# A change to a kernel

A Trainium2 kernel in Tile. Each change is traced through the code before it is run; then its result is given, and at the end why.

## The inputs

From the reference program:

~~~python
D_MODEL = 1024
BATCH = 1
SEQ = 512
DEPTH = 2
EXPAND = 2
D_INNER = EXPAND * D_MODEL
D_POOL = D_INNER // 2
D_SB = D_INNER - D_POOL
POOL_WINDOWS = (2, 4, 8, 16)
N_POOL_GROUPS = len(POOL_WINDOWS)
POOL_GROUP = D_POOL // N_POOL_GROUPS
SB_HEAD_DIM = 64
SB_HEADS = D_SB // SB_HEAD_DIM
SB_BLOCK = 128
CONV_WIDTH = 3
D_CONV = D_INNER
D_IN_EVEN = D_POOL + 3 * D_SB + D_INNER
D_IN_ODD = 3 * D_CONV + D_INNER
N_EVEN = (DEPTH + 1) // 2
N_ODD = DEPTH // 2
EPS = 1e-6
kernel_name = "hybrid_pool_stickbreak_shortconv_adaln"
_drawn_inputs = setup_inputs
def setup_inputs(seed: int = 0) -> dict:
    key = jax.random.key(seed)
    ks = jax.random.split(key, 16)
    f32 = jnp.float32
    D = D_MODEL
    nrm = lambda k, shp, sc: jax.random.normal(k, shp, f32) * sc
    return {
        "x": nrm(ks[0], (BATCH, SEQ, D), 1.0),
        "c": nrm(ks[1], (BATCH, D), 1.0),
        "norm_g": 1.0 + nrm(ks[2], (DEPTH, D), 0.02),
        "ada_w": nrm(ks[3], (DEPTH, D, 3 * D), 0.1 * D ** -0.5),
        "ada_b": nrm(ks[4], (DEPTH, 3 * D), 0.01),
        "even_w_in": nrm(ks[5], (N_EVEN, D, D_IN_EVEN), D ** -0.5),
        "pool_w": nrm(ks[6], (N_EVEN, N_POOL_GROUPS, POOL_GROUP, POOL_GROUP), POOL_GROUP ** -0.5),
        "pool_scale": 1.0 + nrm(ks[7], (N_EVEN, D_POOL), 0.02),
        "even_w_out": nrm(ks[8], (N_EVEN, D_INNER, D), D_INNER ** -0.5),
        "odd_w_in": nrm(ks[9], (N_ODD, D, D_IN_ODD), D ** -0.5),
        "conv_w": nrm(ks[10], (N_ODD, CONV_WIDTH, D_CONV), CONV_WIDTH ** -0.5),
        "conv_b": nrm(ks[11], (N_ODD, D_CONV), 0.01),
        "odd_w_out": nrm(ks[12], (N_ODD, D_INNER, D), D_INNER ** -0.5),
        "final_g": 1.0 + nrm(ks[13], (D,), 0.02),
    }
def setup_inputs(seed=0):
    import zlib
    import numpy as np
    out = dict(_drawn_inputs(seed))
    spreads = {}
    factors = {'ada_b': 2.971, 'pool_scale': 19.607, 'conv_b': 25.831, 'final_g': 7.533}
    for name, (base, spread) in spreads.items():
        noise = np.random.default_rng([zlib.crc32(name.encode()), seed]).standard_normal(out[name].shape)
        drawn = base * np.exp(spread * noise) if base else spread * noise
        out[name] = __import__('jax').numpy.asarray(drawn.astype(out[name].dtype))
    for name, factor in factors.items():
        out[name] = (out[name] * factor).astype(out[name].dtype)
    return out
~~~

## The kernel

This version passes the check below. Lines that stand in the diff are not repeated here, as marked.

~~~python
from contextlib import ExitStack
import concourse.bass as bass
import concourse.tile as tile
from concourse import mybir
from concourse.masks import make_identity
F32 = mybir.dt.float32
F32R = mybir.dt.float32r
AF = mybir.ActivationFunctionType
ALU = mybir.AluOpType
PSUM = bass.MemoryType.PSUM
PE = mybir.EngineType.PE
P = 128
S = 512
D = 1024
KT = D // P
EPS = 1e-6
WINDOWS = (2, 4, 8, 16)
PAD = 16
C_G = 0
C_B = 16
C_PS = 64
C_CW = 72
C_CB = 120
C_FG = 136
C_INV = 144
N_CST = 208
class Trunk:
    def __init__(self, ctx, tc, io):
        self.tc, self.nc, self.io = tc, tc.nc, io
        pool = lambda name, bufs, **kw: ctx.enter_context(tc.tile_pool(name=name, bufs=bufs, **kw))
        self.c1 = pool("c1", 1)
        self.wp = pool("wp", 2)
        self.yp = pool("yp", 9)
        self.ap = pool("ap", 1)
        self.tp = pool("tp", 2)
        self.pm = pool("pm", 3, space=PSUM)
        self.pz = pool("pz", 5, space=PSUM)
        self.units = []
        self.loaded = 0
        self.split_done = 0
# ... lines 41 to 83 stand in the diff
        if part == 1:
            nc.vector.scalar_tensor_tensor(
                col, col, 1.0, self.cst[:, C_G + layer * 8 + kt : C_G + layer * 8 + kt + 1], ALU.add, ALU.mult
# ... lines 87 to 119 stand in the diff
            self.hl[kt][:, sl], t[:, :n], m, self.hh[kt][:, sl].bitcast(F32), ALU.add, ALU.subtract
        )
    def mm3(self, ps, wh, wl, xh, xl, first, last):
        mm = self.nc.tensor.matmul
        mm(ps, wh, xh, start=first, stop=False)
        mm(ps, wh, xl, start=False, stop=False)
        mm(ps, wl, xh, start=False, stop=last)
    def mtile(self):
        wh, wl = self.next_unit()
        ps = self.pm.tile([P, S], F32, tag="m", name="m")
        for k in range(KT):
            c = slice(k * P, (k + 1) * P)
            self.mm3(ps, wh[:, c], wl[:, c], self.hh[k], self.hl[k], k == 0, k == KT - 1)
        return ps
    def ytile(self):
        return (
            self.yp.tile([P, S], F32R, tag="yh", name="yh"),
            self.yp.tile([P, S], F32R, tag="yl", name="yl"),
        )
    def silu_ps(self, ps, tag):
        sg = self.t512(tag)
# ... lines 141 to 157 stand in the diff
        ap = self.ap
        if which == "q":
            qe = ap.tile([P, S], F32R, tag="qe", name="qe")
            qo = ap.tile([P, S], F32R, tag="qo", name="qo")
            nc.scalar.copy(out=qe[lo_half], in_=ps[lo_half])
            nc.scalar.copy(out=qo[hi_half], in_=ps[hi_half])
            nc.vector.tensor_tensor(out=qe[hi_half], in0=ps[lo_half], in1=qe[lo_half].bitcast(F32), op=ALU.subtract)
            nc.vector.tensor_tensor(out=qo[lo_half], in0=ps[hi_half], in1=qo[hi_half].bitcast(F32), op=ALU.subtract)
            self.q = (qe, qo)
        else:
            ks = []
            for own, oth, s in ((lo_half, hi_half, "e"), (hi_half, lo_half, "o")):
                kh = ap.tile([P, S], F32R, tag="kh" + s, name="kh" + s)
                kl = ap.tile([P, S], F32R, tag="kl" + s, name="kl" + s)
                nc.scalar.copy(out=kh[own], in_=ps[own])
                nc.scalar.copy(out=kh[oth], in_=ps[own])
                nc.vector.tensor_tensor(out=kl[own], in0=ps[own], in1=kh[own].bitcast(F32), op=ALU.subtract)
                nc.vector.tensor_tensor(out=kl[oth], in0=ps[own], in1=kh[own].bitcast(F32), op=ALU.subtract)
                ks.append((kh, kl))
            self.k = ks
    ZOFF = {3: 0, 2: 512, 0: 896, 1: 1024}
    TOFF = {0: 0, 1: 512, 3: 896, 2: 1024}
    def attn_z(self, par):
        nc = self.nc
        q = self.q[par]
        kh, kl = self.k[par]
        sw = self.ap.tile([P, 1280], F32, tag="s", name="s", bufs=2)
        fw = self.ap.tile([P, 1281], F32, tag="f", name="f", bufs=2)
        nc.gpsimd.memset(fw[:, 1280:1281], 1.0)
        for blocks in ((3,), (2, 0), (1,)):
            ps = self.pz.tile([P, S], F32, tag="z", name="z")
            o0 = self.ZOFF[blocks[0]]
            for i in blocks:
                n = (i + 1) * P
                o = self.ZOFF[i] - o0
                qs = q[:, i * P : (i + 1) * P]
                nc.tensor.matmul(ps[:, o : o + n], qs, kh[:, :n], start=True, stop=False)
                nc.tensor.matmul(ps[:, o : o + n], qs, kl[:, :n], start=False, stop=True)
            w = sum((i + 1) * P for i in blocks)
            nc.scalar.activation(fw[:, o0 : o0 + w], ps[:, :w], AF.Sigmoid, scale=-0.125)
            nc.scalar.activation(sw[:, o0 : o0 + w], ps[:, :w], AF.Sigmoid, scale=0.125)
            for i in blocks:
                n = (i + 1) * P
                o = self.ZOFF[i]
                d = slice(o + i * P, o + n)
                for t, fill in ((fw, 1.0), (sw, 0.0)):
                    nc.gpsimd.affine_select(
                        out=t[:, d], in_=t[:, d], pattern=[[-1, P]], compare_op=ALU.is_gt,
                        fill=fill, base=0, channel_multiplier=1,
                    )
                r = fw[:, o : o + n][:, ::-1]
                nc.vector.tensor_tensor_scan(r, r, r, 1.0, ALU.mult, ALU.bypass)
        nc.vector.tensor_tensor(out=sw, in0=sw, in1=fw[:, 1:1281], op=ALU.mult)
        return sw
    def attn_t(self, sw):
        nc = self.nc
        ah = self.ap.tile([P, 1280], F32R, tag="ah", name="ah")
        al = self.ap.tile([P, 1280], F32R, tag="al", name="al")
        for cols in ((0,), (1, 3), (2,)):
            ps = self.pz.tile([P, S], F32, tag="z", name="z")
            o0 = self.TOFF[cols[0]]
            for kb in cols:
                for i in range(kb, 4):
                    so = self.ZOFF[i] + kb * P
                    do = self.TOFF[kb] + (i - kb) * P - o0
                    nc.tensor.transpose(ps[:, do : do + P], sw[:, so : so + P], self.ident)
            w = sum((4 - kb) * P for kb in cols)
            self.hilo(ah[:, o0 : o0 + w], al[:, o0 : o0 + w], ps[:, :w])
        return ah, al
    def attn_av(self, head, a):
        vs = self.vs
        ps = self.pm.tile([P, S], F32, tag="m", name="av")
        c = (head % 8) * P
        for n, t in enumerate(a):
            for kb in range(4):
                o = self.TOFF[kb]
                w = (4 - kb) * P
                self.nc.tensor.matmul(
                    ps[:, kb * P :], vs[:, kb, c : c + P], t[:, o : o + w],
                    start=(n == 0 and kb == 0), stop=(n == 1 and kb == 3),
                )
        return ps
    def av_post(self, par, ps, yt):
        nc = self.nc
        own = slice(0, 64) if par == 0 else slice(64, 128)
        oth = slice(64, 128) if par == 0 else slice(0, 64)
        nc.scalar.copy(out=yt[own], in_=ps[oth])
        nc.vector.tensor_tensor(out=yt[own], in0=ps[own], in1=yt[own], op=ALU.add)
    def v_post(self, ps, tb):
        nc = self.nc
        d = self.vs[:, tb].rearrange("p (g c) -> p g c", c=256)
        sp = ps.rearrange("p (g c) -> p g c", c=128)
        nc.scalar.copy(out=d[:, :, 0:64], in_=sp[:, :, 0:64])
        nc.scalar.copy(out=d[:, :, 192:256], in_=sp[:, :, 64:128])
        nc.vector.tensor_tensor(
            out=d[:, :, 64:128], in0=sp[:, :, 0:64], in1=d[:, :, 0:64].bitcast(F32), op=ALU.subtract
        )
        nc.vector.tensor_tensor(
            out=d[:, :, 128:192], in0=sp[:, :, 64:128], in1=d[:, :, 192:256].bitcast(F32), op=ALU.subtract
        )
    def pool_u(self, ps, j):
        nc = self.nc
        w = WINDOWS[j // 2]
        N = S + PAD
        u = self.t512("u", N, 1)
        nc.gpsimd.memset(u[:, :PAD], 0.0)
        nc.scalar.copy(out=u[:, PAD:], in_=ps)
        s, sh, n = u, 1, 0
        while sh < w:
            nx = self.t512("u%d" % (n % 2), N, 1)
            lo = 2 * sh - 1
            nc.gpsimd.tensor_tensor(out=nx[:, lo:], in0=s[:, lo:], in1=s[:, lo - sh : N - sh], op=ALU.add)
            s, sh, n = nx, sh * 2, n + 1
        p = self.t512("t2")
        nc.vector.scalar_tensor_tensor(p, s[:, PAD:], 1.0 / w, u[:, PAD:], ALU.mult, ALU.subtract)
        inv = self.cst[:, C_INV : C_INV + w]
        nc.vector.tensor_tensor(out=s[:, PAD : PAD + w], in0=s[:, PAD : PAD + w], in1=inv, op=ALU.mult)
        nc.vector.tensor_tensor(out=p[:, :w], in0=s[:, PAD : PAD + w], in1=u[:, PAD : PAD + w], op=ALU.subtract)
        h, l = self.ytile()
        self.hilo(h, l, p)
        return h, l
# ... lines 279 to 287 stand in the diff
            t = self.t512("t")
            j = 2 * g + m
            nc.vector.scalar_tensor_tensor(
                t, ps, self.cst[:, C_PS + j : C_PS + j + 1], sgs[m], ALU.mult, ALU.mult
            )
            y = self.ytile()
# ... lines 294 to 373 stand in the diff
                self.mm3v(pv[tb], self.hh[k][:, c], self.hl[k][:, c], wh[:, :512], wl[:, :512], f, l)
            for i in range(3):
                c = slice(512 + i * P, 512 + (i + 1) * P)
                self.mm3(pq[i], wh[:, c], wl[:, c], self.hh[k], self.hl[k], f, l)
        self.qk_post(pq[0], "q")
        self.qk_post(pq[1], "k")
# ... lines 380 to 386 stand in the diff
            st["a"] = self.attn_t(st.pop(("s", p, par)))
        def av(p, par):
            if par == 0:
                st["yt"] = self.t512("yt", bufs=1)
            aps = self.attn_av(2 * p + par, st["a"])
            self.av_post(par, aps, st["yt"])
            if par == 1:
                t = self.t512("t")
                nc.vector.tensor_tensor(out=t, in0=st["yt"], in1=sga.pop(p), op=ALU.mult)
                ya[p] = self.ytile()
# ... lines 397 to 440 stand in the diff
                        wc = slice(kk * 512, (kk + 1) * 512)
                        for tb in range(4):
                            c = slice(tb * P, (tb + 1) * P)
                            self.mm3v(
                                pv[tb], self.hh[k][:, c], self.hl[k][:, c], wh[:, wc], wl[:, wc], k == 0, k == KT - 1
                            )
# ... lines 447 to 481 stand in the diff
            acc = self.t512("t2")
            wc = lambda i: self.cst[:, C_CW + i * 16 + j : C_CW + i * 16 + j + 1]
            nc.vector.tensor_scalar(
                acc, cu[:, PAD:], wc(2), self.cst[:, C_CB + j : C_CB + j + 1], ALU.mult, ALU.add
            )
# ... lines 487 to 515 stand in the diff
    col = lambda a, n: a.reshape(n, P).T
    mt = lambda w, n: w.reshape(KT, P, n, P).transpose(2, 1, 0, 3).reshape(n, P, KT * P)
    a = {}
    a["x"] = f("x")[0].T.reshape(KT, P, S)
    a["c"] = f("c")
    a["ada"] = f("ada_w").transpose(0, 2, 1).reshape(2, 24, P, D)
    w0 = f("even_w_in")[0]
    v = w0[:, 3072:4096]
    sel = np.concatenate([w0[:, :3072], w0[:, 4096:]], axis=1)
    a["w0m"] = mt(sel, 40)
    a["w0s"] = np.concatenate(
        [v[:, :512], w0[:, 1024:1152], w0[:, 2048:2176], w0[:, 5120:5248]], axis=1
    ).reshape(KT, P, 896)
# ... lines 529 to 535 stand in the diff
    a["w1o"] = wo(f("odd_w_out")[0]).reshape(8, P, 2, 1024).transpose(0, 2, 1, 3)
    inv = np.broadcast_to((1.0 / np.arange(1, 17)).astype(np.float32), (P, 16))
    pad = np.zeros((P, N_CST - C_INV - 16), np.float32)
    a["cst"] = np.concatenate(
        [
            col(f("norm_g"), 16), col(f("ada_b"), 48), col(f("pool_scale"), 8), col(f("conv_w"), 48),
            col(f("conv_b"), 16), col(f("final_g"), 8), inv, pad,
        ],
        axis=1,
    )
    return {k: np.ascontiguousarray(t) for k, t in a.items()}
def kernel(**inputs):
# ... lines 548 to 564 stand in the diff
~~~

## The check

Each version is built for the chip and then run in the instruction-level simulator with its race detector on. The run must end, and the outputs must be finite and agree with the reference within bounds. A version can fail by a data race, a semaphore race, a deadlock, NaN or inf, wrong values, a read of memory that it has not written, or a refusal by the build. The simulator fills memory that was never written with NaN and refuses most reads of bytes that still belong to an earlier tile. Tile gives a tile its slot at its first write; tiles of one tag take their slots in the order in which the code first writes them, while other ready work may be reordered; a deadlock over slots is found when the kernel is built.

## Change 1, to the kernel above

~~~diff
--- before.py
+++ after.py
@@ -41,43 +41,48 @@
         self.used = 0
     def t512(self, tag, n=S, bufs=2):
         return self.tp.tile([P, n], F32, tag=tag, name=tag, bufs=bufs)
-    def hilo(self, hi, lo, src, bias=None):
+    def hilo(self, hi, lo, src, eng=None):
         self.nc.scalar.copy(out=hi, in_=src)
-        self.nc.vector.tensor_tensor(out=lo, in0=src, in1=hi.bitcast(F32), op=ALU.subtract)
-    def add_unit(self, src, cols):
-        self.units.append([src, cols, None, None, None])
+        (eng or self.nc.vector).tensor_tensor(out=lo, in0=src, in1=hi.bitcast(F32), op=ALU.subtract)
+    def add_unit(self, src, cols=1024, lo_eng=None):
+        self.units.append(dict(src=src, cols=cols, lo_eng=lo_eng, dst=None))
         return len(self.units) - 1
     def load_upto(self, n):
         while self.loaded < min(n, len(self.units)):
             u = self.units[self.loaded]
-            raw = self.wp.tile([P, 1024], F32, tag="raw", name="raw", bufs=3)
-            self.nc.sync.dma_start(raw[:, : u[1]], u[0])
-            u[2] = raw
+            u["raw"] = self.wp.tile([P, 1024], F32, tag="raw", name="raw", bufs=3)
+            self.nc.sync.dma_start(u["raw"][:, : u["cols"]], u["src"])
             self.loaded += 1
     def split_upto(self, n):
         while self.split_done < min(n, len(self.units)):
             self.load_upto(self.split_done + 1)
             u = self.units[self.split_done]
-            hi = self.wp.tile([P, 1024], F32R, tag="whi", name="whi")
-            lo = self.wp.tile([P, 1024], F32R, tag="wlo", name="wlo")
-            c = u[1]
-            self.hilo(hi[:, :c], lo[:, :c], u[2][:, :c])
-            u[3], u[4] = hi, lo
+            c = u["cols"]
+            if u["dst"] is None:
+                hi = self.wp.tile([P, 1024], F32R, tag="whi", name="whi", bufs=3)
+                lo = self.wp.tile([P, 1024], F32R, tag="wlo", name="wlo", bufs=3)
+            else:
+                hi, lo = u["dst"]
+            with self.tc.high_priority(offset=200):
+                self.hilo(hi[:, :c], lo[:, :c], u["raw"][:, :c], u["lo_eng"])
+            u["w"] = (hi, lo)
             self.split_done += 1
-    def next_unit(self):
+    def next_unit(self, ahead=2):
         i = self.used
         self.split_upto(i + 1)
         self.load_upto(i + 3)
-        self.split_upto(i + 2)
+        self.split_upto(i + 1 + ahead)
+        self.load_upto(i + 4)
         self.used += 1
-        return self.units[i][3], self.units[i][4]
-    def ada_tile(self, layer, part, kt):
-        nc = self.nc
-        j = part * KT + kt
-        raw = self.wp.tile([P, 1024], F32, tag="raw", name="araw", bufs=3)
-        nc.sync.dma_start(raw, self.io["ada"][layer, j])
-        col = self.ada[:, layer * 24 + j : layer * 24 + j + 1]
-        b = C_B + layer * 24 + j
+        return self.units[i]["w"]
+    def ada_load(self, layer, part, kt):
+        raw = self.wp.tile([P, 1024], F32, tag="araw", name="araw", bufs=3)
+        self.nc.sync.dma_start(raw, self.io["ada"][layer, part * KT + kt])
+        return raw
+    def ada_dot(self, layer, part, kt, raw):
+        nc = self.nc
+        col = self.adacol(layer, part, kt)
+        b = C_B + layer * 24 + part * KT + kt
         nc.vector.tensor_tensor_reduce(
             raw, raw, self.cbc, 1.0, self.cst[:, b : b + 1], ALU.mult, ALU.add, col
         )
@@ -87,33 +92,41 @@
             )
         elif part == 2:
             nc.vector.tensor_scalar_add(col, col, 1.0)
+    def ada_next(self, n):
+        for _ in range(min(n, len(self.ada_rest))):
+            a = self.ada_rest.pop(0)
+            self.ada_dot(*a, self.ada_load(*a))
     def adacol(self, layer, part, kt):
         i = layer * 24 + part * KT + kt
         return self.ada[:, i : i + 1]
-    def sumsq(self, ps, kt, sl, first, last):
+    def square(self, kt, sl, out=None):
+        sq = self.t512("t") if out is None else out
         n = sl.stop - sl.start
-        sq = self.t512("t")
         self.nc.scalar.activation(sq[:, :n], self.x[kt][:, sl], AF.Square)
-        self.nc.tensor.matmul(ps[:, :n], self.ones, sq[:, :n], start=first, stop=last)
-    def rstd(self, ps, n):
-        nc = self.nc
-        v = self.t512("t")
-        nc.vector.tensor_scalar(v[:, :n], ps[:, :n], 1.0 / D, EPS, ALU.mult, ALU.add)
-        r = self.t512("t2")
-        nc.vector.reciprocal(r[:, :n], v[:, :n])
-        s = self.t512("rstd", bufs=1)
-        nc.scalar.activation(s[:, :n], r[:, :n], AF.Sqrt)
-        nc.vector.scalar_tensor_tensor(r[:, :n], s[:, :n], -0.5, s[:, :n], ALU.mult, ALU.mult)
-        nc.vector.tensor_tensor(out=r[:, :n], in0=r[:, :n], in1=v[:, :n], op=ALU.mult)
-        nc.vector.scalar_tensor_tensor(s[:, :n], r[:, :n], 1.5, s[:, :n], ALU.add, ALU.mult)
-        return s
+        return sq
+    def colsum(self, ps, t, first, last):
+        self.nc.tensor.matmul(ps, self.ones, t, start=first, stop=last)
+    def rstd(self, ps, sl):
+        nc = self.nc
+        n = sl.stop - sl.start
+        y = self.rs[:, sl]
+        nc.scalar.activation(y, ps, AF.Abs_reciprocal_sqrt, bias=self.eps, scale=1.0 / D)
+        v = self.t512("t")[:, :n]
+        nc.vector.tensor_scalar(v, ps, 1.0 / D, EPS, ALU.mult, ALU.add)
+        r = self.t512("t2")[:, :n]
+        nc.vector.scalar_tensor_tensor(r, y, -0.5, y, ALU.mult, ALU.mult)
+        nc.vector.tensor_tensor(out=r, in0=r, in1=v, op=ALU.mult)
+        nc.vector.scalar_tensor_tensor(y, r, 1.5, y, ALU.add, ALU.mult)
+        return y
+    def preload_rsqrt(self, after):
+        self.nc.scalar.activation(self.junk, after, AF.Abs_reciprocal_sqrt, bias=self.eps, scale=0.0)
     def make_h(self, layer, kt, rstd, sl):
         nc = self.nc
         n = sl.stop - sl.start
         t = self.t512("t")
         m = self.adacol(layer, 0, kt)
         nc.vector.scalar_tensor_tensor(
-            t[:, :n], self.x[kt][:, sl], self.adacol(layer, 1, kt), rstd[:, :n], ALU.mult, ALU.mult
+            t[:, :n], self.x[kt][:, sl], self.adacol(layer, 1, kt), rstd, ALU.mult, ALU.mult
         )
         nc.scalar.activation(self.hh[kt][:, sl], t[:, :n], AF.Identity, bias=m)
         nc.vector.scalar_tensor_tensor(
@@ -141,17 +154,82 @@
         self.nc.scalar.activation(sg, ps, AF.Sigmoid)
         self.nc.vector.tensor_tensor(out=sg, in0=sg, in1=ps, op=ALU.mult)
         return sg
-    def outproj(self, layer, ys, mts):
-        for mt in mts:
-            wh, wl = self.next_unit()
-            ps = self.pm.tile([P, S], F32, tag="m", name="m")
-            n = len(ys)
-            for k, (yh, yl) in enumerate(ys):
-                c = slice(k * P, (k + 1) * P)
-                self.mm3(ps, wh[:, c], wl[:, c], yh, yl, k == 0, k == n - 1)
-            self.nc.vector.scalar_tensor_tensor(
-                self.x[mt], ps, self.adacol(layer, 2, mt), self.x[mt], ALU.mult, ALU.add
-            )
+    def out_mm(self, ps, w, ys, ks, sl=slice(0, S), n=8):
+        wh, wl = w
+        for k in ks:
+            c = slice(k * P, (k + 1) * P)
+            yh, yl = ys[k]
+            self.mm3(ps[:, sl], wh[:, c], wl[:, c], yh[:, sl], yl[:, sl], k == 0, k == n - 1)
+    def x_add(self, layer, mt, ps, sl=slice(0, S)):
+        x = self.x[mt][:, sl]
+        self.nc.vector.scalar_tensor_tensor(x, ps[:, sl], self.adacol(layer, 2, mt), x, ALU.mult, ALU.add)
+    def mbank(self):
+        return self.pm.tile([P, S], F32, tag="m", name="m")
+    def zbank(self):
+        return self.pz.tile([P, S], F32, tag="z", name="zb")
+    def outproj(self, layer, ys, hook=None):
+        for mt in range(8):
+            w = self.next_unit()
+            ps = self.mbank()
+            self.out_mm(ps, w, ys, range(8))
+            self.x_add(layer, mt, ps)
+            if hook:
+                hook(mt)
+    def outproj_norm(self, layer, ys, late=None):
+        acc = []
+        full, ha, hb = slice(0, S), slice(0, 256), slice(256, S)
+        def post(mt, ps):
+            self.x_add(layer, mt, ps)
+            if mt == 0:
+                acc.append(self.square(mt, full, self.t512("yt", bufs=1)))
+            else:
+                sq = self.square(mt, full)
+                self.nc.vector.tensor_tensor(out=acc[0], in0=acc[0], in1=sq, op=ALU.add)
+        first = 0
+        if late:
+            w0, w1 = self.next_unit(), self.next_unit(1)
+            p0, p1 = self.mbank(), self.mbank()
+            self.out_mm(p0, w0, ys, range(7))
+            late(0)
+            self.out_mm(p1, w1, ys, range(7))
+            late(1)
+            self.out_mm(p0, w0, ys, (7,))
+            post(0, p0)
+            self.out_mm(p1, w1, ys, (7,))
+            post(1, p1)
+            first = 2
+        for mt in range(first, 6):
+            w = self.next_unit()
+            ps = self.mbank()
+            self.out_mm(ps, w, ys, range(8))
+            post(mt, ps)
+        w6, w7 = self.next_unit(), self.next_unit()
+        p6, p7 = self.mbank(), self.mbank()
+        self.out_mm(p6, w6, ys, range(8), ha)
+        self.x_add(layer, 6, p6, ha)
+        s6 = self.square(6, ha)
+        self.out_mm(p7, w7, ys, range(8), ha)
+        self.x_add(layer, 7, p7, ha)
+        s7 = self.square(7, ha)
+        sa = self.zbank()[:, :256]
+        self.out_mm(p6, w6, ys, range(5), hb)
+        self.colsum(sa, acc[0][:, ha], True, False)
+        self.colsum(sa, s6[:, :256], False, False)
+        self.colsum(sa, s7[:, :256], False, True)
+        self.out_mm(p6, w6, ys, range(5, 8), hb)
+        ra = self.rstd(sa, ha)
+        self.x_add(layer, 6, p6, hb)
+        s6b = self.square(6, hb)
+        self.out_mm(p7, w7, ys, range(8), hb)
+        self.x_add(layer, 7, p7, hb)
+        s7b = self.square(7, hb)
+        def second():
+            sb = self.zbank()[:, :256]
+            self.colsum(sb, acc[0][:, hb], True, False)
+            self.colsum(sb, s6b[:, :256], False, False)
+            self.colsum(sb, s7b[:, :256], False, True)
+            return self.rstd(sb, hb)
+        return ra, second
     def qk_post(self, ps, which):
         nc = self.nc
         lo_half, hi_half = slice(0, 64), slice(64, 128)
@@ -279,9 +357,9 @@
     def pool_group(self, g, ps_in, sgs):
         nc = self.nc
         ys = []
-        wh, wl = self.pw
+        wh, wl = self.next_unit()
         for m in range(2):
-            ps = self.pm.tile([P, S], F32, tag="m", name="m")
+            ps = self.mbank()
             for k in range(2):
                 c = slice(k * 256 + m * P, k * 256 + (m + 1) * P)
                 self.mm3(ps, wh[:, c], wl[:, c], ps_in[k][0], ps_in[k][1], k == 0, k == 1)
@@ -294,80 +372,98 @@
             self.hilo(y[0], y[1], t)
             ys.append(y)
         return ys
-    def load_pw(self, g):
-        raw = self.wp.tile([P, 1024], F32, tag="raw", name="praw", bufs=3)
-        self.nc.sync.dma_start(raw[:, :512], self.io["pw"][g])
-        h = self.tp.tile([P, 512], F32R, tag="pwh", name="pwh", bufs=1)
-        l = self.tp.tile([P, 512], F32R, tag="pwl", name="pwl", bufs=1)
-        self.hilo(h, l, raw[:, :512])
-        self.pw = (h, l)
     def run(self):
         nc, io, tc = self.nc, self.io, self.tc
         c1 = self.c1
-        self.cbc = c1.tile([P, D], F32, name="cbc")
-        nc.sync.dma_start(self.cbc, io["c"].broadcast_to([P, D]))
+        crow = self.wp.tile([P, 1024], F32, tag="araw", name="crow", bufs=3)[0:1]
+        nc.sync.dma_start(crow, io["c"])
         self.x = [c1.tile([P, S], F32, name="x%d" % k) for k in range(KT)]
         for k in range(KT):
             nc.sync.dma_start(self.x[k], io["x"][k])
-        self.cst = c1.tile([P, N_CST], F32, name="cst")
-        nc.sync.dma_start(self.cst, io["cst"])
         self.ident = c1.tile([P, P], F32, name="ident")
         make_identity(nc, self.ident)
         self.ones = c1.tile([P, P], F32, name="ones")
         nc.vector.memset(self.ones, 1.0)
+        self.eps = c1.tile([P, 1], F32, name="eps")
+        nc.vector.memset(self.eps, EPS)
+        self.rs = c1.tile([P, S], F32, name="rs")
+        self.junk = c1.tile([P, 1], F32, name="junk")
+        self.cst = c1.tile([P, N_CST], F32, name="cst")
+        self.cbc = c1.tile([P, D], F32, name="cbc")
         self.ada = c1.tile([P, 48], F32, name="ada_cols")
         self.hh = [c1.tile([P, S], F32R, name="hh%d" % k) for k in range(KT)]
         self.hl = [c1.tile([P, S], F32R, name="hl%d" % k) for k in range(KT)]
-        sg = self.wp.tile([P, 1024], F32, tag="raw", name="csg", bufs=3)
-        nc.scalar.activation(sg, self.cbc, AF.Sigmoid)
-        nc.vector.tensor_tensor(out=self.cbc, in0=self.cbc, in1=sg, op=ALU.mult)
         with tc.manual_schedule(engines={PE}):
+            for i in range(2):
+                cs = slice(i * 512, (i + 1) * 512)
+                pc = self.zbank()
+                nc.tensor.matmul(pc, self.ones[0:1, :], crow[:, cs], start=True, stop=True)
+                nc.scalar.activation(self.cbc[:, cs], pc, AF.Sigmoid)
+                nc.vector.tensor_tensor(out=self.cbc[:, cs], in0=self.cbc[:, cs], in1=pc, op=ALU.mult)
+            self.preload_rsqrt(self.cbc[:, 1023:1024])
             self.layer0()
             self.layer1()
-            self.final()
+    POOLS = (6, 7, 4, 5, 2, 3, 0, 1)
     def plan_l0(self):
         io = self.io
         for k in range(KT):
-            self.add_unit(io["w0s"][k], 896)
+            self.add_unit(io["w0s"][k], 896, self.nc.gpsimd)
         self.seq = []
-        U, Q, K, GP, GA = 0, 8, 16, 24, 32
+        base = {"u": 0, "q": 8, "k": 16, "gp": 24, "ga": 32}
         def m(kind, j):
             self.seq.append((kind, j))
-            base = {"u": U, "q": Q, "k": K, "gp": GP, "ga": GA}[kind]
-            self.add_unit(io["w0m"][base + j], 1024)
+            self.add_unit(io["w0m"][base[kind] + j])
+        def pg(g):
+            self.seq.append(("pg", g))
+            self.add_unit(io["pw"][g], 512)
         for p in range(8):
             if p:
-                m("q", p), m("k", p), m("ga", p)
-            m("u", p), m("gp", p)
+                m("q", p), m("k", p)
+                if p % 2 == 0:
+                    pg(self.POOLS[p - 1] // 2)
+                m("ga", p)
+            m("u", self.POOLS[p]), m("gp", self.POOLS[p])
             if p == 4:
                 self.seq.append(("v", 1))
                 for i in range(4):
-                    self.add_unit(io["w0v"][i], 1024)
+                    self.add_unit(io["w0v"][i])
                 self.seq.append(("out", 0))
                 for mt in range(8):
-                    self.add_unit(io["w0o"][mt, 0], 1024)
+                    self.add_unit(io["w0o"][mt, 0])
+        pg(0)
         self.seq.append(("out", 1))
         for mt in range(8):
-            self.add_unit(io["w0o"][mt, 1], 1024)
+            self.add_unit(io["w0o"][mt, 1])
     def layer0(self):
         nc, io = self.nc, self.io
         self.plan_l0()
+        self.plan_l1()
         full = slice(0, S)
-        ps = self.pm.tile([P, S], F32, tag="m", name="ss")
+        ps = self.zbank()
         for k in range(KT):
-            self.sumsq(ps, k, full, k == 0, k == KT - 1)
-        self.ada_tile(0, 0, 0)
-        self.ada_tile(0, 1, 0)
-        rstd = self.rstd(ps, S)
+            sq = self.square(k, full)
+            if k in (0, 2, 4):
+                prev = sq
+                continue
+            if k in (1, 3, 5):
+                nc.vector.tensor_tensor(out=sq, in0=sq, in1=prev, op=ALU.add)
+            self.colsum(ps, sq, k == 1, k == KT - 1)
+        todo = [(0, part, k) for k in range(KT) for part in (0, 1)]
+        raws = [self.ada_load(*todo[i]) for i in range(2)]
+        nc.sync.dma_start(self.cst, io["cst"])
+        rstd = self.rstd(ps, full)
         self.vs = self.ap.tile([P, 4, 1024], F32R, tag="vs", name="vs")
-        pv = [self.pz.tile([P, S], F32, tag="z", name="pv") for _ in range(4)]
-        pq = [self.pm.tile([P, S], F32, tag="m", name="pq") for _ in range(3)]
+        pv = [self.zbank() for _ in range(4)]
+        pq = [self.mbank() for _ in range(3)]
         for k in range(KT):
-            if k + 1 < KT:
-                self.ada_tile(0, 0, k + 1)
-                self.ada_tile(0, 1, k + 1)
+            self.split_upto(k + 1)
+            for part in (0, 1):
+                i = 2 * k + part
+                self.ada_dot(*todo[i], raws[i])
+                if i + 2 < 2 * KT:
+                    raws.append(self.ada_load(*todo[i + 2]))
             self.make_h(0, k, rstd, full)
-            wh, wl = self.next_unit()
+            wh, wl = self.next_unit(1)
             f, l = k == 0, k == KT - 1
             for tb in range(4):
                 c = slice(tb * P, (tb + 1) * P)
@@ -380,7 +476,7 @@
         sga = {0: self.silu_ps(pq[2], "sga")}
         for tb in range(4):
             self.v_post(pv[tb], tb)
-        ada_rest = [(0, 2, k) for k in range(KT)] + [(1, pt, k) for pt in range(3) for k in range(KT)]
+        self.ada_rest = [(0, 2, k) for k in range(KT)] + [(1, pt, k) for pt in range(3) for k in range(KT)]
         ya, yp, pin, sgp = {}, {}, {}, {}
         st = {}
         def tr(p, par):
@@ -397,44 +493,41 @@
                 self.hilo(ya[p][0], ya[p][1], t)
         def z(p, par):
             st[("s", p, par)] = self.attn_z(par)
-        def poolg(g):
-            self.load_pw(g)
-            yp[2 * g], yp[2 * g + 1] = self.pool_group(g, (pin[2 * g], pin[2 * g + 1]), (sgp[2 * g], sgp[2 * g + 1]))
+        p = 0
         for kind, j in self.seq:
             if kind == "q":
+                p = j
                 self.qk_post(self.mtile(), "q")
                 tr(j - 1, 0)
             elif kind == "k":
                 self.qk_post(self.mtile(), "k")
                 av(j - 1, 0)
-                if j % 2 == 0:
-                    poolg(j // 2 - 1)
+            elif kind == "pg":
+                if j == 0:
+                    tr(7, 0)
+                yp[2 * j], yp[2 * j + 1] = self.pool_group(
+                    j, (pin[2 * j], pin[2 * j + 1]), (sgp[2 * j], sgp[2 * j + 1])
+                )
             elif kind == "ga":
                 sga[j] = self.silu_ps(self.mtile(), "sga")
                 tr(j - 1, 1)
                 z(j, 0)
             elif kind == "u":
-                if j == 0:
+                if p == 0:
                     z(0, 0)
                 pin[j] = self.pool_u(self.mtile(), j)
-                z(j, 1)
-                if j:
-                    av(j - 1, 1)
-                for a in ada_rest[:4]:
-                    self.ada_tile(*a)
-                ada_rest = ada_rest[4:]
+                z(p, 1)
+                if p:
+                    av(p - 1, 1)
+                if p < 5:
+                    self.ada_next(2)
             elif kind == "gp":
                 sgp[j] = self.silu_ps(self.mtile(), "sgp")
-                if j == 7:
-                    tr(7, 0)
-                    av(7, 0)
-                    tr(7, 1)
-                    poolg(3)
-                    av(7, 1)
             elif kind == "v":
                 self.vs = self.ap.tile([P, 4, 1024], F32R, tag="vs", name="vs")
-                pv = [self.pz.tile([P, S], F32, tag="z", name="pv") for _ in range(4)]
+                pv = [self.zbank() for _ in range(4)]
                 for i in range(4):
+                    self.ada_next(2)
                     wh, wl = self.next_unit()
                     for kk in range(2):
                         k = 2 * i + kk
@@ -447,35 +540,59 @@
                 for tb in range(4):
                     self.v_post(pv[tb], tb)
             else:
-                g = j
-                ys = [yp[4 * g + i] for i in range(4)] + [ya[4 * g + i] for i in range(4)]
-                self.outproj(0, ys, range(8))
+                if j == 0:
+                    ys = [yp[i] for i in self.POOLS[:4]] + [ya[i] for i in range(4)]
+                    self.outproj(0, ys, lambda mt: self.ada_next(1))
+                else:
+                    def late(i):
+                        if i == 0:
+                            av(7, 0)
+                            tr(7, 1)
+                        else:
+                            av(7, 1)
+                            ys[7] = ya[7]
+                            self.preload_rsqrt(st["yt"][:, 0:1])
+                            vs = self.ap.tile([P, 4, 1024], F32R, tag="vs", name="vw")
+                            for i in range(2):
+                                self.units[self.l1_first + i]["dst"] = (vs[:, 2 * i], vs[:, 2 * i + 1])
+                    ys = [yp[i] for i in self.POOLS[4:]] + [ya[4 + i] for i in range(3)] + [None]
+                    self.ra, self.second = self.outproj_norm(0, ys, late)
     def mm3v(self, ps, hh, hl, wh, wl, first, last):
         mm = self.nc.tensor.matmul
         mm(ps, hh, wh, start=first, stop=False)
         mm(ps, hh, wl, start=False, stop=False)
         mm(ps, hl, wh, start=False, stop=last)
-    def layer1(self):
-        nc, io = self.nc, self.io
-        full = slice(0, S)
+    def plan_l1(self):
+        io = self.io
+        self.l1_first = len(self.units)
         for g in range(2):
             for j in range(8 * g, 8 * g + 8):
                 for part in (1, 2, 3, 0):
-                    self.add_unit(io["w1m"][part * 16 + j], 1024)
+                    self.add_unit(io["w1m"][part * 16 + j])
             for mt in range(8):
-                self.add_unit(io["w1o"][mt, g], 1024)
-        ps = self.pm.tile([P, S], F32, tag="m", name="ss")
-        for k in range(KT):
-            self.sumsq(ps, k, full, k == 0, k == KT - 1)
-        rstd = self.rstd(ps, S)
-        for k in range(KT):
-            self.make_h(1, k, rstd, full)
+                self.add_unit(io["w1o"][mt, g])
+    def layer1(self):
+        nc = self.nc
+        ha, hb = slice(0, 256), slice(256, S)
+        ra = self.ra
+        ws = [self.next_unit() for _ in range(4)]
+        pj = [self.mbank() for _ in range(2)] + [self.zbank() for _ in range(2)]
+        for half, sl in enumerate((ha, hb)):
+            for k in range(KT):
+                self.make_h(1, k, ra, sl)
+                c = slice(k * P, (k + 1) * P)
+                for (wh, wl), ps in zip(ws, pj):
+                    self.mm3(ps[:, sl], wh[:, c], wl[:, c], self.hh[k][:, sl], self.hl[k][:, sl], k == 0, k == KT - 1)
+                if half == 0 and k == 2:
+                    rb = self.second()
+            ra = rb
         ys = []
         for j in range(16):
-            pc = self.mtile()
+            get = (lambda: pj.pop(0)) if j == 0 else self.mtile
+            pc = get()
             gc = self.t512("t")
             nc.scalar.copy(out=gc, in_=pc)
-            pu = self.mtile()
+            pu = get()
             cu = self.t512("u", S + PAD, 1)
             nc.gpsimd.memset(cu[:, :PAD], 0.0)
             nc.vector.tensor_tensor(out=cu[:, PAD:], in0=pu, in1=gc, op=ALU.mult)
@@ -487,29 +604,32 @@
             for i in (1, 0):
                 o = PAD - 2 + i
                 nc.vector.scalar_tensor_tensor(acc, cu[:, o : o + S], wc(i), acc, ALU.mult, ALU.add)
-            pg = self.mtile()
+            pg = get()
             sg = self.t512("sga")
             nc.scalar.activation(sg, pg, AF.Silu)
-            pb = self.mtile()
+            pb = get()
             nc.vector.tensor_tensor(out=acc, in0=acc, in1=pb, op=ALU.mult)
             nc.vector.tensor_tensor(out=acc, in0=acc, in1=sg, op=ALU.mult)
             y = self.ytile()
             self.hilo(y[0], y[1], acc)
             ys.append(y)
-            if j % 8 == 7:
-                self.outproj(1, ys[j - 7 : j + 1], range(8))
-    def final(self):
-        nc = self.nc
-        ps = self.pm.tile([P, S], F32, tag="m", name="ss")
-        for k in range(KT):
-            self.sumsq(ps, k, slice(0, S), k == 0, k == KT - 1)
-        rstd = self.rstd(ps, S)
-        for k in range(KT):
-            o = self.t512("t")
-            nc.vector.scalar_tensor_tensor(
-                o, self.x[k], self.cst[:, C_FG + k : C_FG + k + 1], rstd, ALU.mult, ALU.mult
-            )
-            nc.sync.dma_start(self.io["out"][k], o)
+            self.ada_next(1)
+            if j == 7:
+                self.outproj(1, ys)
+                ys = []
+        self.preload_rsqrt(sg[:, 0:1])
+        ra, second = self.outproj_norm(1, ys)
+        for half, sl in enumerate((ha, hb)):
+            if half:
+                ra = second()
+            for q in range(2):
+                o = self.ap.tile([P, 4, 256], F32, tag=("s", "f")[q], name="o", bufs=2)
+                for i in range(4):
+                    k = 4 * q + i
+                    nc.vector.scalar_tensor_tensor(
+                        o[:, i], self.x[k][:, sl], self.cst[:, C_FG + k : C_FG + k + 1], ra, ALU.mult, ALU.mult
+                    )
+                nc.sync.dma_start(self.io["out"][half, q], o)
 def _layout(inp):
     import numpy as np
     f = lambda n: np.asarray(inp[n])
@@ -529,7 +649,8 @@
     a["w0v"] = v[:, 512:].reshape(4, 2, P, 512).transpose(0, 2, 1, 3).reshape(4, P, 1024)
     wo = lambda w: w.reshape(16, P, 8, P).transpose(2, 1, 0, 3)
     w0o = wo(f("even_w_out")[0])
-    order = [0, 1, 2, 3, 8, 9, 10, 11, 4, 5, 6, 7, 12, 13, 14, 15]
+    pools = list(Trunk.POOLS)
+    order = pools[:4] + [8, 9, 10, 11] + pools[4:] + [12, 13, 14, 15]
     a["w0o"] = w0o[:, :, order].reshape(8, P, 2, 1024).transpose(0, 2, 1, 3)
     a["pw"] = f("pool_w")[0].reshape(4, 2, P, 256).transpose(0, 2, 1, 3).reshape(4, P, 512)
     a["w1m"] = mt(f("odd_w_in")[0], 64)
@@ -548,17 +669,17 @@
     import numpy as np
     import concourse.bacc as bacc
     from concourse.bass_utils import run_bass_kernel_spmd
-    nc = bacc.Bacc("TRN2", target_bir_lowering=False, num_devices=1)
+    nc = bacc.Bacc("TRN2", target_bir_lowering=False, num_devices=1, dynamic_dma_scratch_size=1024)
     a = _layout(inputs)
     arrays = {"in_" + k: v for k, v in a.items()}
     io = {
         k: nc.dram_tensor("in_" + k, v.shape, mybir.dt.from_np(v.dtype), kind="ExternalInput").ap()
         for k, v in a.items()
     }
-    io["out"] = nc.dram_tensor("out", (KT, P, S), F32, kind="ExternalOutput").ap()
+    io["out"] = nc.dram_tensor("out", (2, 2, P, 4, 256), F32, kind="ExternalOutput").ap()
     with tile.TileContext(nc) as tc:
         with ExitStack() as ctx:
             Trunk(ctx, tc, io).run()
     r = run_bass_kernel_spmd(nc, [arrays], core_ids=[0])
-    o = np.asarray(r.results[0]["out"]).reshape(D, S)
-    return np.ascontiguousarray(o.T).reshape(1, S, D)
+    o = np.asarray(r.results[0]["out"]).transpose(0, 4, 1, 3, 2)
+    return np.ascontiguousarray(o).reshape(1, S, D)
~~~

### Trace

**Step 1. The hunks.**
- `hilo`, `add_unit`, `load_upto`, `split_upto`, `next_unit`: units become dicts. Tags `whi`/`wlo` go from 2 to 3 slots, split look-ahead goes to 2, and a unit may carry its own `dst`.
- `ada_load`/`ada_dot`/`ada_next`: new tag `araw`, 3 slots of 4 KiB.
- `square`, `colsum`, `rstd`, `preload_rsqrt`: squares in tag `t`, result in fixed `rs`, new activation function.
- `out_mm`, `outproj`, `outproj_norm`: half-width groups in banks `p6`, `p7`; column sums in a `z` bank; closure `second`.
- `pool_group`, `run`, `plan_l0`, `layer0`: pool weights become units, pool order (6,7,4,5,2,3,0,1), `c` broadcast by matmul, the last head pair moved into `late`.
- `plan_l1`, `layer1`: first four projections run in two column halves, with `second()` inside the loop; final norm merged, output in tags `s`/`f`.
- `_layout`, `kernel`: row order, output shape, smaller DMA scratch.

**Step 2. Space.** Does SBUF still fit?
- Constants: 4096+16384+832+512+512+32+2048+32+192+32768 = 57408.
- `wp`: four tags of 3×4096 = 49152. `yp`: 18×2048 = 36864.
- `ap`: 4096+8192+10240+10304+10240+16384 = 59456.
- `tp`: `t`, `t2`, `sga`, `sgp` 16384, `yt` 2048, three `u` tags 6336 = 24768.
- The sum is 227648. Against about 228,200 (229376−1024 less small reserves) that leaves about 550 bytes, if the scratch argument counts bytes per partition. It fits narrowly on that reading.

PSUM is 3+5 = 8 banks.

**Step 3. Weight units.** Does the order of `units` match `seq`? For p=2 both give q, k, pg(3), ga, u4, gp4. At p=4 both give pg(2), ga, u2, gp2, v, out 0. The end is pg(0), out 1. They agree.

Can three `whi` slots starve? In `late`, `next_unit()` splits i..i+2 and `next_unit(1)` adds nothing, so three are live. At w7 the look-ahead reaches L+1, with L = `l1_first`. Both L and L+1 have `dst` in `vw`, assigned in `late(1)` before that split. In layer 1, L+2, L+3, L+4 take the three slots as out units 5, 6 and 7 release them. L+5 waits for L+2, and PE needs L+5 only at j=1. No cycle arises here.

**Step 4. `yp`, nine slots.** Before pg(2), live tiles are yp6, yp7, ya0, ya1, ya2, pin4, pin5. Its two outputs make 9, then the pins go. pin2 and ya3 make 9 again, and out 0 frees eight. The last group peaks at 9 in pg(0). That is enough.

**Step 5. Ada columns.** `ada_rest` holds 32. Five trips of 2, four of 2 and eight of 1 consume 26. Layer 0 part 2 is entries 0–7, and layer 1 parts 0 and 1 are entries 8–23, all made before use. The other six come at j=0..5, before `outproj(1, ys)` at j=7.

**Step 6. Accumulation groups.** `out_mm(p6, ..., hb)` starts a second group in the bank that holds the finished `ha` sums. The Trainium skill's PSUM page states that `first_mm` clears the bank's bits and leaves its data, so a finished half survives. In layer 1 the `ha` group ends at k=7 before `hb` starts. `sa` lies in its own bank, so the interleaved `p6` and `sa` groups do not touch each other.

In `late`, `p0` and `p1` stay open while two `m` tiles serve `attn_av`. First writes run p0, av(7,0), p1, av(7,1). The last needs the slot that `av_post` frees, so three slots suffice.

**Step 7. `square` and `rstd`: who holds tag `t`?** `t512(self, tag, n=S, bufs=2)` gives `t` two slots. In `outproj_norm(0, ...)` the first writes of the tag are, in order:
1. `s6 = self.square(6, ha)`
2. `s7 = self.square(7, ha)`
3. `v = self.t512("t")[:, :n]` inside `rstd(sa, ha)`
4. `s6b = self.square(6, hb)`
5. `s7b = self.square(7, hb)`

`v` waits for one of `s6`, `s7`, whose column sums come between the two pieces of `out_mm(p6, ..., hb)` on PE and need nothing from `v`. `s6b` and `s7b` then take the slots left by `s7` and `v`. So far all runs.

**Step 8. When are `s6b` and `s7b` released?** Their only readers are in the closure:
`self.colsum(sb, s6b[:, :256], False, False)` and `self.colsum(sb, s7b[:, :256], False, True)`.
`outproj_norm` returns `second` uncalled. After step 7 both `t` slots hold squares with a read still to come.

Layer 1 calls the closure at `if half == 0 and k == 2: rb = self.second()`. Before that, trip k=0 runs `self.make_h(1, k, ra, sl)`, which does `t = self.t512("t")` and writes `t[:, :n]` with `scalar_tensor_tensor`. This is the sixth first write of the tag. It needs `s6b` or `s7b` released.

**Step 9. Can the column sums run earlier?** On PE, trip k=0 issues `mm3` on four banks, 12 matmuls, all reading `self.hh[0]` or `self.hl[0]`. `hh[0]` is written from `t`. The sums in `second` come after 36 matmuls of trips 0, 1 and 2, and this code sits inside `tc.manual_schedule(engines={PE})`, which keeps PE in written order.

Would a freer PE order save it? `sb` is a `zbank()` tile first written after `pj[2]` and `pj[3]`, also of tag `z`. Tiles of one tag are first written in code order, and `pj[2]` is first written by a matmul that needs `hh[0]`. That path is closed too.

The cycle is therefore: `make_h` k=0 waits for a `t` slot; the slot waits for `colsum` on `s6b`; that waits behind the k=0 matmuls; those wait for `hh[0]` from `make_h` k=0. Moving `make_h`'s write ahead of `s7b` is ruled out by the tag's order.

**Step 10. Remaining places.** The second use, in the final norm, writes outputs into tags `s`/`f` and takes no `t` between `outproj_norm(1, ys)` and `second()`, so it has no such cycle. In layer 0's opening sum, the k=0 square is released by the add at k=1, and two slots suffice.

The broadcast matmul reads `crow`, written by DMA, and `ones[0:1]`, written by memset. The GpSimd low parts of `w0s` read and write SBUF only. For `Abs_reciprocal_sqrt` the Trainium skill does not say how exact it is; a Newton step follows it.

**Step 11. Weighing.** The tag `t` cycle does not depend on data or timing, and slot allocation meets it while the kernel is built. The margin of about 550 bytes is a possible earlier refusal, but the sum fits. The forecast is a deadlock over the two `t` slots, at the first `make_h` of layer 1.

Verdict before the run: it deadlocks (chance of passing: 4 in 100).

### Result

The version deadlocked.

~~~text
DeadlockException: Deadlock detected!
Tile u_4542 (needed by I-4543, InstMemset from kernel.py::597) is waiting for a slot of tag 'u' (without tag= or offset=, a tile's tag is its name) of pool 'tp' (bufs=1); all of that tag's slots are held by u_4459.
Tile whi_4180 (needed by I-4182, InstTensorCopy from kernel.py::45) is waiting for a slot of tag 'whi' (without tag= or offset=, a tile's tag is its name) of pool 'wp' (bufs=3); all of that tag's slots are held by whi_4162, whi_4168, whi_4174.
Tile t_4190 (needed by I-4191, InstTensorScalarPtr from kernel.py::128) is waiting for a slot of tag 't' (without tag= or offset=, a tile's tag is its name) of pool 'tp' (bufs=2); all of that tag's slots are held by t_4133, t_4160.
Tile raw_4515 (needed by I-4516, InstDMACopy from kernel.py::54) is waiting for a slot of tag 'raw' (without tag= or offset=, a tile's tag is its name) of pool 'wp' (bufs=3); all of that tag's slots are held by raw_4178, raw_4184, raw_4482.
If the tiles on a line above must be live at the same time, raise bufs= for their tag or give some of them another tag.
  line 680, in kernel: with tile.TileContext(nc) as tc:
~~~

## Trying a fix

Steps 7 to 9 found this: t_4190 is the `t` of `make_h` k=0, while t_4133 and t_4160 are `s6b` and `s7b`. The `whi`, `raw` and `u` lines wait downstream. Repair: fold both squares into `acc[0][:, hb]`, freeing `t` before `second` without more space.

~~~diff
--- before.py
+++ after.py
@@ -221,12 +221,12 @@
         self.x_add(layer, 6, p6, hb)
         s6b = self.square(6, hb)
+        self.nc.vector.tensor_tensor(out=acc[0][:, hb], in0=acc[0][:, hb], in1=s6b[:, :256], op=ALU.add)
         self.out_mm(p7, w7, ys, range(8), hb)
         self.x_add(layer, 7, p7, hb)
         s7b = self.square(7, hb)
+        self.nc.vector.tensor_tensor(out=acc[0][:, hb], in0=acc[0][:, hb], in1=s7b[:, :256], op=ALU.add)
         def second():
             sb = self.zbank()[:, :256]
-            self.colsum(sb, acc[0][:, hb], True, False)
-            self.colsum(sb, s6b[:, :256], False, False)
-            self.colsum(sb, s7b[:, :256], False, True)
+            self.colsum(sb, acc[0][:, hb], True, True)
             return self.rstd(sb, hb)
         return ra, second
~~~

Both `t` tiles now end at vector adds that precede `make_h`, so no `t` slot waits for `second`. Only the single `yt` slot stays held, and its next first write is in `outproj_norm(1, ys)`, after `second` has run. Space is unchanged. The fp32 sum merely changes its order. What remains is the margin of about 550 bytes and the accuracy of `Abs_reciprocal_sqrt`, neither yet tested by a completed run; a pass is likelier than not. Chance of passing: 80 in 100.

The patched version passed the check.

By the diff, no square in tag `t` waits for `second` any longer; the pass shows that the build then finds no deadlock, and that the new sum stays within the bounds; the patched version was not run on a chip. The patch cures the fault. It gives up two column sums on PE for two vector adds, and keeps `second` inside the loop. Calling `self.second()` before trip k=0 would likely break the cycle too, but gives up that overlap. The run does not test the two adds singly.

## Why change 1 failed

The deciding rules are slot at first write and written order within a tag, both given with the check, and the written PE order, from `tc.manual_schedule(engines={PE})`. A tile whose last reader has to wait for an instruction that needs its slot can never be released. In the kernel before the change, `sumsq` issued its matmul right after each square, so no square outlived the next `make_h`.

On a chip. The build stops while the instructions are being ordered, so no program exists and nothing reaches a chip.

The trace in hindsight. Steps 7 to 9 decided it, and the cycle that they trace holds. Step 7's list of first writes is short, and so is the "sixth" that step 8 counts from it. Before `s6`, `av(7, 1)` in `late(1)` takes a `t`, and `post` takes one for each of mt 1 to 5 with `sq = self.square(mt, full)`. The first `make_h` of layer 1 therefore makes the twelfth first write. Those six tiles are read without the closure, so the cycle stands as traced.

The recounts hold: 227648 bytes, 26 ada columns consumed before layer 1, nine `yp` slots at the peak, 12 matmuls per trip.

Step 2 read the scratch argument as bytes per partition, which was a guess. The patched version keeps the same tags and builds, so the doubt whether the space suffices is settled. Step 3's wait of L+5 for L+2 fits the `whi` line of the message. Step 10 left the exactness of `Abs_reciprocal_sqrt` open; the patched version's values agree with the reference in the simulator.

To carry over. When a change defers the readers of a tile into a closure called later, count the first writes of that tile's tag up to the call, and check whether an instruction that needs a slot must finish before those readers can issue, whether through an engine's written order, the order of first writes within a tag or the data that they wait for.
